# A change to a kernel

A Trainium2 kernel in raw Bass. Each change is traced through the code before it is run; then its result is given, and at the end why.

## The inputs

From the reference program:

~~~python
D_MODEL = 1024
BATCH = 1
SEQ = 256
DEPTH = 2
N_A_LAYERS = DEPTH // 2
N_B_LAYERS = DEPTH - N_A_LAYERS
N_DENSE = (DEPTH + 1) // 2
N_MOE = DEPTH // 2
RMS_EPS = 1e-6
A_HEADS = 4
A_INNER = D_MODEL
A_HEAD_DIM = A_INNER // A_HEADS
A_CONV = 4
A_CHUNK = 64
B_HEADS = 16
B_HEAD_DIM = D_MODEL // B_HEADS
B_KV_GROUPS = 4
B_REP = B_HEADS // B_KV_GROUPS
CMP_LEN = 32
CMP_STRIDE = 16
CMP_HIDDEN = 256
SEL_BLOCK = 64
SEL_TOPN = 16
WINDOW = 512
NSA_Q_BLOCK = 32
FORCED_SCORE = 1e4
FFN_DENSE = 2816
N_EXPERTS = 8
TOP_K = 2
FFN_EXPERT = 3584
FFN_TOKEN_BLOCK = 128
kernel_name = "yoco_mlstm_nsa_moe_block"
_drawn_inputs = setup_inputs
def setup_inputs(seed: int = 0) -> dict:
    key = jax.random.key(seed)
    ks = jax.random.split(key, 24)
    f32 = jnp.float32
    def nrm(k, shape, s):
        return jax.random.normal(k, shape, f32) * s
    D = D_MODEL
    HD = B_HEADS * B_HEAD_DIM
    GD = B_KV_GROUPS * B_HEAD_DIM
    i_bias = nrm(ks[4], (N_A_LAYERS, A_HEADS), 0.1)
    f_bias = jnp.linspace(3.0, 6.0, A_HEADS, dtype=f32)[None, :] + nrm(ks[5], (N_A_LAYERS, A_HEADS), 0.1)
    return {
        "x": nrm(ks[0], (BATCH, SEQ, D), 1.0),
        "norm_mix": 1.0 + nrm(ks[1], (DEPTH, D), 0.02),
        "norm_ffn": 1.0 + nrm(ks[2], (DEPTH, D), 0.02),
        "a_w_in": nrm(ks[3], (N_A_LAYERS, D, 4 * A_INNER + 2 * A_HEADS), D ** -0.5),
        "a_b_gate": jnp.concatenate([i_bias, f_bias], axis=-1),
        "a_conv": nrm(ks[6], (N_A_LAYERS, A_CONV, 2 * A_INNER), A_CONV ** -0.5),
        "a_norm_h": 1.0 + nrm(ks[7], (N_A_LAYERS, A_INNER), 0.02),
        "a_w_out": nrm(ks[8], (N_A_LAYERS, A_INNER, D), A_INNER ** -0.5),
        "norm_kv": 1.0 + nrm(ks[9], (D,), 0.02),
        "b_w_kv": nrm(ks[10], (D, 6 * GD), D ** -0.5),
        "b_cmp_pos": nrm(ks[11], (CMP_LEN, 2, B_HEAD_DIM), 0.02),
        "b_cmp_w1": nrm(ks[12], (2, CMP_LEN * B_HEAD_DIM, CMP_HIDDEN), (CMP_LEN * B_HEAD_DIM) ** -0.5),
        "b_cmp_w2": nrm(ks[13], (2, CMP_HIDDEN, B_HEAD_DIM), CMP_HIDDEN ** -0.5),
        "b_w_q": nrm(ks[14], (N_B_LAYERS, D, HD + 3 * B_HEADS), D ** -0.5),
        "b_b_gate": nrm(ks[15], (N_B_LAYERS, 3 * B_HEADS), 0.02),
        "b_w_out": nrm(ks[16], (N_B_LAYERS, HD, D), HD ** -0.5),
        "f_w_gu": nrm(ks[17], (N_DENSE, D, 2 * FFN_DENSE), D ** -0.5),
        "f_w_down": nrm(ks[18], (N_DENSE, FFN_DENSE, D), FFN_DENSE ** -0.5),
        "m_router": nrm(ks[19], (N_MOE, D, N_EXPERTS), D ** -0.5),
        "m_w_gu": nrm(ks[20], (N_MOE, N_EXPERTS, D, 2 * FFN_EXPERT), D ** -0.5),
        "m_w_down": nrm(ks[21], (N_MOE, N_EXPERTS, FFN_EXPERT, D), FFN_EXPERT ** -0.5),
        "norm_final": 1.0 + nrm(ks[22], (D,), 0.02),
    }
def setup_inputs(seed=0):
    import zlib
    import numpy as np
    out = dict(_drawn_inputs(seed))
    spreads = {}
    factors = {'norm_kv': 2.724, 'b_cmp_pos': 3.321, 'b_b_gate': 5.025, 'norm_final': 2.824}
    for name, (base, spread) in spreads.items():
        noise = np.random.default_rng([zlib.crc32(name.encode()), seed]).standard_normal(out[name].shape)
        drawn = base * np.exp(spread * noise) if base else spread * noise
        out[name] = __import__('jax').numpy.asarray(drawn.astype(out[name].dtype))
    for name, factor in factors.items():
        out[name] = (out[name] * factor).astype(out[name].dtype)
    return out
~~~

## The kernel

This version passes the check below. Parts that the changes do not touch are left out, as marked.

~~~python
import concourse.bass as bass
from concourse import mybir
from contextlib import ExitStack
P = 128
D, T = 1024, 256
NT, KD = T // P, D // P
HA, DA = 4, 256
HB, DB, G, R = 16, 64, 4, 4
NC_, CL, CS = 15, 32, 16
CH = 256
FD, NE, FE = 2816, 8, 3584
EPS = 1e-6
# ... lines 13 to 15 left out
SLOT = 2048
RAW, SPLIT = 7, 4
# ... lines 18 to 21 left out
XW = 2 * 16 * G * NC_ + 12
XM = G * NC_ + 12
AHEAD = 3
SC = 4
TURN = 4
C_GAIN = 0
C_CONV = C_GAIN + 56
# ... lines 29 to 33 left out
WS = 72
C_END = C_WS + KD * WS
def trunk(nc, x, packed, wts, moe, norm_ffn1, norm_final, out):
    F32, FR, I32 = mybir.dt.float32, mybir.dt.float32r, mybir.dt.int32
# ... lines 38 to 41 left out
    def sb(name, shape, dt=F32, at=None):
        size = 4
        for n in shape[1:]:
            size *= n
        if at is None:
            at = edge[0]
            edge[0] = (at + size + 31) // 32 * 32
        return nc.alloc_sbuf_tensor_at(name, list(shape), dt, offset=at), at
    raw, raw_at = sb("raw", [P, RAW, SLOT])
    w_hi, _ = sb("w_hi", [P, SPLIT, SLOT], FR)
    w_lo, _ = sb("w_lo", [P, RAW, SLOT], FR, raw_at)
    xs, _ = sb("xs", [P, NT, D])
    xn, xn_at = sb("xn", [P, NT, D])
    ht_hi, ht_at = sb("ht_hi", [P, KD, T], FR)
    ht_lo, _ = sb("ht_lo", [P, KD, T], FR)
    at_hi, a0 = sb("at_hi", [P, 22 * T], FR)
    at_lo, _ = sb("at_lo", [P, 22 * T], FR)
    arena_end = edge[0]
    sg, sg_at = sb("sg", [P, NT, 512])
    av, _ = sb("av", [P, NT, 512])
    pk, pk_at = sb("pk", [P, C_END])
    ws_hi, _ = sb("ws_hi", [P, KD, WS], FR)
    ws_lo, _ = sb("ws_lo", [P, KD, WS], FR)
    ident, _ = sb("ident", [P, P])
    tri_mask, tri_at = sb("tri_mask", [P, T])
    small, small_at = sb("small", [P, 512])
    sel_oh, _ = sb("sel_oh", [P, NT, P], FR)
    slot_iota, _ = sb("slot_iota", [P, P])
    rows, _ = sb("rows", [4, 8, T], F32, sg_at)
    o = a0
    qk, _ = sb("qk", [P, 16, T], F32, o); o += 16 * T * 4
    va, _ = sb("va", [P, NT, HA, DA + 1], F32, o); o += NT * HA * (DA + 1) * 4
    og, _ = sb("og", [P, NT, D], F32, o); o += NT * D * 4
    wd, _ = sb("wd", [P, HA, 384], F32, o); o += HA * 384 * 4
    pd, _ = sb("pd", [P, 2, 384], F32, o); o += 2 * 384 * 4
    nsel, _ = sb("nsel", [4, HA, P], F32, o); o += HA * P * 4
    assert o <= arena_end
    o = a0
    kt, _ = sb("kt", [P, 2, G, T], F32, o); o += 2 * G * T * 4
    vv, _ = sb("vv", [P, NT, 2, G * DB], F32, o); o += NT * 2 * G * DB * 4
    qt, _ = sb("qt", [P, 8, T], F32, o); o += 8 * T * 4
    ct_at = o
    ct, _ = sb("ct", [P, 2, G, T], F32, o); o += 2 * G * T * 4
    xf_at = o
    xf, _ = sb("xf", [P, XW], F32, o); o += (XW * 4 + 31) // 32 * 32
    hidt, _ = sb("hidt", [P, 2, 2, G * NC_], F32, o); o += 4 * G * NC_ * 4
    vbd, _ = sb("vbd", [P, G, R * DB], F32, o); o += G * R * DB * 4
    kc, _ = sb("kc", [P, G * NC_], F32, o); o += 64 * 4
    dat, _ = sb("dat", [P, NT, T], F32, o); o += NT * T * 4
    att, _ = sb("att", [P, 2, 2, 32], F32, o); o += 128 * 4
    gat, _ = sb("gat", [P, NT, 48], F32, o); o += 96 * 4
    coef, _ = sb("coef", [P, 2, 32], F32, o); o += 64 * 4
    assert o <= arena_end, (o, arena_end)
    xc_hi, _ = sb("xc_hi", [P, XW], FR, ct_at)
    xc_lo, _ = sb("xc_lo", [P, XW], FR, sg_at)
    hid, _ = sb("hid", [G * NC_, 2, CH], F32, small_at)
    sc, _ = sb("sc", [P, SC, 512], F32, xf_at)
    ptg = [sb("pt_even", [P, 4, R, P], F32, sg_at)[0], sb("pt_odd", [P, 4, R, P], F32, ct_at)[0]]
    pc, _ = sb("pc", [P, HB, 32], F32, small_at)
    hg_hi, _ = sb("hg_hi", [P, NT, D], FR, a0 + 28 * P * 4)
    hg_lo, _ = sb("hg_lo", [P, NT, D], FR, a0 + 22 * T * 4 + 28 * P * 4)
    pct, _ = sb("pct", [P, NT, 512], F32, xn_at)
    rows_g, _ = sb("rows_g", [P, D], F32, xn_at)
    y_hi, _ = sb("y_hi", [P, D], FR, xn_at)
    y_lo, _ = sb("y_lo", [P, D], FR, xn_at + D * 4)
    g1b, _ = sb("g1b", [P, D], F32, sg_at)
    gfb, _ = sb("gfb", [P, D], F32, ht_at)
    dcb, dcb_at = sb("dcb", [P, NT, HB, NC_])
    cval, _ = sb("cval", [P, NT, NC_])
    ones, _ = sb("ones", [P, P])
    tri1, _ = sb("tri1", [P, P])
    tri8, _ = sb("tri8", [P, NE, NE])
    selt, _ = sb("selt", [P, 2 * P], FR)
    gcol, _ = sb("gcol", [P, 1])
    iot, _ = sb("iot", [P, NE])
    tab, _ = sb("tab", [1, 32], I32)
    posj, _ = sb("posj", [P, NT, COLS])
    gatej, _ = sb("gatej", [P, NT, COLS])
    consts, _ = sb("consts", [P, 4])
    stats, _ = sb("stats", [P, 64])
    cmx, _ = sb("cmx", [P, 2, HB])
    big8, _ = sb("big8", [P, 2, NT * NE * NE], F32, dcb_at)
    rt, _ = sb("rt", [P, 16, NT * NE])
    picks, _ = sb("picks", [P, 12, NE], F32, dcb_at)
    pwork, _ = sb("pwork", [P, NT, 8, NE], F32, dcb_at + 12 * NE * 4)
# ... lines 127 to 132 stand in the diff
        return ctx.enter_context(nc.semaphore(name))
    landed = [sem(f"landed{i}") for i in range(RAW)]
    s_hi, s_lo, s_used, s_hh = sem("hi_ready"), sem("lo_ready"), sem("slot_used"), sem("half_hi_ready")
# ... lines 136 to 142 left out
    s_xt, s_hth, s_htl = sem("transposed"), sem("ht_hi_ready"), sem("ht_lo_ready")
    s_y, s_xu = sem("y_ready"), sem("x_updated")
    s_gp, s_rows = sem("gate_product"), sem("rows_ready")
    s_sf, s_sfc = sem("small_features"), sem("small_features_copied")
# ... lines 147 to 150 left out
    s_v, s_vc, s_o, s_oc = sem("v_product"), sem("v_copied"), sem("o_product"), sem("o_gated")
# ... lines 152 to 155 left out
    s_kva, s_kvd = sem("kv_copied_act"), sem("kv_copied_dve")
    s_xf, s_xch = sem("blocks_ready"), sem("blocks_hi")
    s_hid, s_hidt, s_hidc = sem("hidden_ready"), sem("hidden_transposed"), sem("hidden_t_copied")
    s_w2, s_kc = sem("compressed"), sem("compressed_copied")
    s_qc = sem("q_copied")
    s_ng, s_ngb, s_nge = sem("nsa_gates"), sem("nsa_gates_biased"), sem("nsa_gates_exp")
# ... lines 162 to 172 left out
    s_gah, s_gal = sem("gathered_hi"), sem("gathered_lo")
    s_gc, s_gates = sem("place_gates_copied"), sem("token_gates_ready")
# ... lines 175 to 181 stand in the diff
        ring = {id(raw): RAW, id(w_lo): RAW}.get(id(buf), SPLIT)
        return buf[:, n % ring, :].rearrange("p (a b) -> p a b", b=b)
# ... lines 184 to 190 left out
    def tile_ready(engine, sem_, c, t, n):
        if t == 0:
            engine.wait_ge(sem_, c + 1)
        else:
            engine.wait_ge(s_used, n + 1)
# ... lines 196 to 199 left out
    def _(sp):
        def load(n, src, base=0, off=0):
            if base or n >= RAW:
                sp.wait_ge(s_used, off + n - RAW + 1)
# ... lines 204 to 304 left out
    def _(act):
        a = nc.scalar.activation
        done = [0]
        def split_to(m):
            while done[0] <= min(m, N0 - 1 + TURN):
                n = done[0]
                act.wait_ge(landed[n % RAW], 16 * (n // RAW + 1))
                if n >= SPLIT:
                    act.wait_ge(s_used, n - SPLIT + 1)
                a(w_hi[:, n % SPLIT, :], raw[:, n % RAW, :], ACT.Copy).then_inc(s_hi, 1)
                done[0] += 1
        def split_half(n, second):
            if not second:
                act.wait_ge(landed[n % RAW], 16 * (n // RAW + 1))
                act.wait_ge(s_used, n - SPLIT + 1)
            w = slice(1024 * second, 1024 * second + 1024)
            a(w_hi[:, n % SPLIT, w], raw[:, n % RAW, w], ACT.Copy).then_inc(s_hi if second else s_hh, 1)
            if second:
                done[0] += 1
        def squares(i, updates=None):
            for t in range(NT):
                if updates is not None:
                    act.wait_ge(s_xu, updates + 2 * (t + 1))
# ... lines 328 to 343 stand in the diff
            a(rows[:, 2, :], rows[:, 2, :], ACT.Exp, scale=-1.0).then_inc(s_ac, 1)
            act.wait_ge(s_ac, 1)
            a(rows[:, 2, :], rows[:, 2, :], ACT.Ln, bias=consts[0:4, 1:2]).then_inc(s_lnd, 1)
        def em_rows():
            act.wait_ge(s_rows, 1)
            a(rows[:, 7, :], rows[:, 6, :], ACT.Exp, scale=-1.0).then_inc(s_rows, 1)
            act.wait_ge(s_cols, 1)
            a(small[:, 16:32], B[5][:, 0:16], ACT.Copy).then_inc(s_colc, 1)
        for s in range(8):
            split_to(s + AHEAD)
            act.wait_ge(s_used, QK0 + s + 1)
            for b in (0, 1):
                blk = 2 * s + b
                a(qk[:, blk, :], B[s % 3][:, b * 256:b * 256 + 256], ACT.Copy,
                  scale=pk[:, C_CONV + 4 * blk + 3:C_CONV + 4 * blk + 4]).then_inc(s_qka, 1)
# ... lines 359 to 363 left out
        for h in range(HA):
            act.wait_ge(s_arg, 2 * h + 2)
            act.wait_ge(s_colc, 1)
            a(wd[:, h, 0:T], wd[:, h, 0:T], ACT.Exp, bias=small[:, 16 + h:17 + h]).then_inc(s_wd, 1)
            a(wd[:, h, T:384], wd[:, h, T:384], ACT.Exp, bias=small[:, 20 + h:21 + h]).then_inc(s_wd, 1)
        for c in range(2):
            split_to(V0 + 2 * c + 1 + AHEAD)
            for t in range(NT):
                tile_ready(act, s_v, c, t, V0 + 2 * c + 1)
                a(va[:, t, 2 * c:2 * c + 2, 0:DA], B[2 + t - 2 * c][:, :].rearrange("p (h d) -> p h d", h=2),
                  ACT.Copy).then_inc(s_vc, 1)
# ... lines 375 to 378 left out
        def head_out(h):
            act.wait_ge(s_den, h + 1)
            for t in range(NT):
                a(xn[:, t, h * DA:(h + 1) * DA], num_banks(h)[t][:, 0:DA], ACT.Copy,
                  scale=stats[:, 52 + t:53 + t]).then_inc(s_hs, 1)
# ... lines 384 to 389 left out
        for h in range(HA):
            split_to(O0 + h + AHEAD)
# ... lines 392 to 394 left out
                o_gate(0)
            if h < 3:
# ... lines 397 to 406 stand in the diff
        def dense_high(c):
            for b in range(2 if c < 5 else 1):
                act_high(B[4 + b][:, :], at_hi[:, (4 * c + 2 * b) * T:(4 * c + 2 * b + 2) * T], 2 * c + b + 1)
        for c in range(6):
            n = FF0 + 4 * c
            width = 512 if c < 5 else 256
            split_to(n + (1 if c < 5 else 0) + AHEAD)
# ... lines 414 to 419 left out
                dense_high(c - 1)
            split_to(n + (3 if c < 5 else 1) + AHEAD)
# ... lines 422 to 429 stand in the diff
            lower = bank[0:64, :].rearrange("p (b t) -> p b t", b=2)
# ... lines 431 to 470 stand in the diff
        def cmp_t(t):
            act.wait_ge(s_ct, t + 1)
            a(pct[:, cmp_tile(t), :], B[7][:, :], ACT.Copy).then_inc(s_ctc, 1)
        def head_exp(n):
            lk = P * (head(n)[0] + 1)
            act.wait_ge(s_ab, n + 1)
            for b in range(2):
                v = sc[:, n % SC, b * lk:(b + 1) * lk]
                a(v, v, ACT.Exp, bias=att[:, 0, b, n:n + 1], accum_out=att[:, 1, b, n:n + 1]).then_inc(s_ae, 1)
        def head_t(n):
# ... lines 481 to 485 left out
            a(ptg[grp % 2][:, 0:blocks, n % R, :], B[(3, 6)[n % 2]][:, 0:blocks * P].rearrange("p (b q) -> p b q", b=blocks),
              ACT.Copy).then_inc(s_atc, 1)
        def group_high(grp):
            t, g = ORDER[grp]
            act.wait_ge(s_av, grp + 1)
            for odd in range(2):
                a(ht_hi[64 * odd:64 * odd + 64, 2 * g:2 * g + 2, t * P:(t + 1) * P],
                  B[4 + grp % 2][0:64, :].rearrange("p (k o q) -> p o k q", k=2, o=2)[:, odd, :, :],
                  ACT.Copy).then_inc(s_aoh, 1)
        head_exp(0)
        for n in range(2 * HB):
            first = sc[:, n % SC, 0:P * (head(n)[0] + 1)]
            act.wait_ge(s_cf, n + 1)
            a(first, first, ACT.Copy, scale=coef[:, 0, n:n + 1]).then_inc(s_sca, 1)
# ... lines 500 to 505 left out
            if n in (4, 12):
# ... lines 507 to 514 stand in the diff
        group_high(2 * G - 1)
        act.dma_start(g1b[:], norm_ffn1.partition_broadcast(P).rearrange("p a d -> p (a d)")).then_inc(s_g1b, 16)
# ... lines 517 to 523 stand in the diff
            act.wait_ge(s_hgx, t + 1)
            a(hg_hi[:, t, :], xn[:, t, :], ACT.Copy).then_inc(s_hgh, 1)
        act.wait_ge(s_le, 1)
        a(rt[:, 2, :], rt[:, 1, :], ACT.Exp).then_inc(s_lex, 1)
        def gathered_rows(n):
            for h in range(2):
                act.wait_ge(s_ga, n + h + 1)
                a(rows_g[:, h * 512:(h + 1) * 512], B[h][:, :], ACT.Copy).then_inc(s_gr, 1)
        def gathered_high(n, width=P):
            for h in range(2):
                act.wait_ge(s_gt, n + h + 1)
                a(ht_hi[:, 2 * h:2 * h + 2, :].rearrange("p k (o t) -> p (k o) t", o=2)[:, :, 0:width],
                  B[4 + h][:, :].rearrange("p (k t) -> p k t", k=4)[:, :, 0:width], ACT.Copy).then_inc(s_gah, 1)
        gathered_rows(0)
        gathered_high(0)
        def job(i, kind):
            nxt = [TURN]
            def split(m):
                while nxt[0] <= m:
                    n = N0 + nxt[0]
                    act.wait_ge(landed[n % RAW], at_job(i, kind, 16 * JOB_SLOTS // RAW, 16 * (n // RAW + 1)))
                    act.wait_ge(s_used, at_job(i, kind, JOB_SLOTS, n - SPLIT + 1))
                    a(w_hi[:, (n + kind * JOB_SLOTS) % SPLIT, :], raw[:, n % RAW, :], ACT.Copy).then_inc(s_hi, 1)
                    nxt[0] += 1
            def used(s):
                act.wait_ge(s_used, at_job(i, kind, JOB_SLOTS, N0 + s + 1))
            def job_high(c):
                act.wait_ge(s_tp, at_job(i, kind, 7, 11 + c + 1))
                a(at_hi[:, 4 * c * P:(4 * c + 4) * P], B[4 + c % 2][:, :], ACT.Copy).then_inc(s_tph, 1)
# ... lines 553 to 555 left out
            def high_b(c):
                act.wait_ge(s_avt, i * 7 + (c + 1))
                a(at_hi[:, 4 * c * P:(4 * c + 4) * P].rearrange("p (k t) -> p k t", k=4)[:, :, 0:CAP_B],
                  avt[:, c % 2, :].rearrange("p (k t) -> p k t", k=4), ACT.Copy).then_inc(s_tph, 1)
# ... lines 560 to 563 left out
            a(gcol[:], B[6][:, 2 * P:2 * P + 1], ACT.Copy).then_inc(s_gc, 1)
# ... lines 565 to 601 left out
            for h in range(2):
# ... lines 603 to 606 left out
                a(y_hi[:, h * 512:(h + 1) * 512], B[2 + h][:, :], ACT.Copy, scale=gcol[:, 0:1]).then_inc(s_yh, 1)
# ... lines 608 to 618 left out
    def _(dve):
        v = nc.vector
        done, ch = [0], [0]
        def split_to(m):
            while done[0] <= min(m, N0 - 1 + TURN):
                n = done[0]
                dve.wait_ge(s_hi, n + 1)
                v.tensor_tensor(w_lo[:, n % RAW, :], raw[:, n % RAW, :], w_hi[:, n % SPLIT, :].bitcast(F32),
                                ALU.subtract).then_inc(s_lo, 1)
                done[0] += 1
        def split_half(n, second):
            dve.wait_ge(s_hi if second else s_hh, n + 1 if second else 1)
            w = slice(1024 * second, 1024 * second + 1024)
            ins = v.tensor_tensor(w_lo[:, n % RAW, w], raw[:, n % RAW, w], w_hi[:, n % SPLIT, w].bitcast(F32), ALU.subtract)
            if second:
                ins.then_inc(s_lo, 1)
                done[0] += 1
# ... lines 636 to 639 left out
        def normed(i):
            for t in range(NT):
# ... lines 642 to 654 stand in the diff
                if n < 3:
                    dve.wait_ge(s_y, 3 * stage + n + 1)
                else:
                    dve.wait_ge(s_used, last_slot + 1)
# ... lines 659 to 662 left out
        v.tensor_tensor(ws_lo[:].rearrange("p k n -> p (k n)"), pk[:, C_WS:C_END],
                        ws_hi[:].rearrange("p k n -> p (k n)").bitcast(F32), ALU.subtract).then_inc(s_wslo, 1)
        ht_low(0, 0)
        def gate_rows():
# ... lines 667 to 669 left out
            v.scalar_tensor_tensor(rows[:, 2, :], rows[:, 1, :], -1.0, rows[:, 1, :], ALU.mult, ALU.max).then_inc(s_lnx, 1)
# ... lines 671 to 750 left out
        def dense_low(c):
            for b in range(2 if c < 5 else 1):
                dve.wait_ge(s_tph, 2 * c + b + 1)
                dst = slice((4 * c + 2 * b) * T, (4 * c + 2 * b + 2) * T)
                v.tensor_tensor(at_lo[:, dst], B[4 + b][:, :], at_hi[:, dst].bitcast(F32), ALU.subtract).then_inc(s_tpl, 1)
        for c in range(6):
            n = FF0 + 4 * c
            width = 512 if c < 5 else 256
            split_to(n + (1 if c < 5 else 0) + AHEAD)
            if c:
                dense_low(c - 1)
            split_to(n + (3 if c < 5 else 1) + AHEAD)
            for t in range(NT):
# ... lines 764 to 767 left out
                v.tensor_tensor(av[:, t, 0:width], sg[:, t, 0:width], B[2 + t][:, 0:width], ALU.mult).then_inc(s_mul, 1)
        dense_low(5)
# ... lines 770 to 776 stand in the diff
                dve.wait_ge(s_kvd, 2 * c + 2)
                dst = xf[:, 960 * c:960 * c + 960].rearrange("p (j n) -> p j n", j=16)
                for g in range(G):
                    src = ct[:, c, g, :]
                    blocks = bass.AP(src.tensor, src.offset, [list(src.ap[0]), [2, 16], [CS, NC_]])
                    pos = pk[:, C_POS + 16 * c:C_POS + 16 * c + 16].rearrange("p (j o) -> p j o", o=1).broadcast_to([P, 16, NC_])
                    ins = v.tensor_tensor(dst[:, :, g * NC_:(g + 1) * NC_], blocks, pos, ALU.add)
                    if g == G - 1:
                        dve.wait_ge(s_dc, ch[0])
                        ins.then_inc(s_xf, 1)
# ... lines 787 to 810 stand in the diff
                            B[2][:, T:T + 2 * WS].rearrange("p (t n) -> p t n", t=2)[:, :, col:col + 24],
                            pk[:, C_BG + 24 * n:C_BG + 24 * n + 24].rearrange("p (o n) -> p o n", o=1)
                            .broadcast_to([P, 2, 24]), ALU.add).then_inc(s_ngb, 1)
        dve.wait_ge(s_nge, 1)
# ... lines 815 to 821 stand in the diff
                dve.wait_ge(s_ct, t)
            p = pc[:, :, 0:NC_]
            step(v.tensor_tensor(p, B[7][:, :].rearrange("p (h n) -> p h n", n=32)[:, :, 0:NC_], dcb[:, cmp_tile(t), :, :], ALU.add))
            step(v.tensor_reduce(cmx[:, 0, :], p, AX.X, ALU.max))
            v.tensor_tensor(p, p, cmx[:, 0, :].rearrange("p (h o) -> p h o", o=1).broadcast_to([P, HB, NC_]),
                            ALU.subtract).then_inc(s_cb, 1)
        def cmp_sums(t):
            dve.wait_ge(s_ce, t + 1)
            p = pc[:, :, 0:NC_]
            step(v.tensor_tensor(p, p, cval[:, cmp_tile(t), :].rearrange("p (o n) -> p o n", o=1).broadcast_to([P, HB, NC_]),
                                 ALU.mult))
            step(v.tensor_reduce(cmx[:, 1, :], p, AX.X, ALU.add))
        def cmp_probs(t):
# ... lines 835 to 839 left out
            v.tensor_tensor(p, p, cmx[:, 1, :].rearrange("p (h o) -> p h o", o=1).broadcast_to([P, HB, NC_]),
                            ALU.mult).then_inc(s_cp, 1)
        def head_bias(n):
# ... lines 843 to 847 left out
            dst = sc[:, n % SC, 0:2 * lk].rearrange("p (b k) -> p b k", b=2)
# ... lines 849 to 852 left out
            v.tensor_reduce(att[:, 0, :, n:n + 1], dst, AX.X, ALU.max, negate=True).then_inc(s_ab, 1)
        def head_scale(n):
# ... lines 855 to 858 left out
            v.tensor_tensor(coef[:, :, n:n + 1], coef[:, :, n:n + 1],
                            gat[:, t, 3 * h + 1:3 * h + 3].rearrange("p (b o) -> p b o", o=1), ALU.mult).then_inc(s_cf, 1)
            dve.wait_ge(s_cf, n + 1)
            last = sc[:, n % SC, lk:2 * lk]
            v.tensor_scalar(last, last, coef[:, 1, n:n + 1], None, ALU.mult).then_inc(s_scd, 1)
        def group_low(grp):
            t, g = ORDER[grp]
            dve.wait_ge(s_aoh, 2 * grp + 2)
            for odd in range(2):
                dst = (slice(64 * odd, 64 * odd + 64), slice(2 * g, 2 * g + 2), slice(t * P, (t + 1) * P))
                v.tensor_tensor(ht_lo[dst], B[4 + grp % 2][0:64, :].rearrange("p (k o q) -> p o k q", k=2, o=2)[:, odd, :, :],
                                ht_hi[dst].bitcast(F32), ALU.subtract).then_inc(s_aol, 1)
# ... lines 871 to 873 left out
        for n in range(2 * HB):
# ... lines 875 to 881 left out
            if n in (2, 10):
                cmp_probs(n // 10)
# ... lines 884 to 890 stand in the diff
        split_to(N0 - 2 + AHEAD)
        residual(2, (0, 1, 2, 7), N0 - 1)
# ... lines 893 to 899 stand in the diff
        def one_hot(j, cap=P):
            for t in range(NT):
# ... lines 902 to 909 left out
        step(v.tensor_copy(L, B[4][:, T:T + NT * WS].rearrange("p (t e) -> p t e", t=NT)[:, :, 64:64 + NE]))
# ... lines 911 to 919 left out
        v.tensor_tensor(r[1], L, r[4][:, :, 0:1].broadcast_to([P, NT, NE]), ALU.subtract).then_inc(s_le, 1)
# ... lines 921 to 924 left out
        for t in range(NT):
            dve.wait_ge(s_hgh, t + 1)
            v.tensor_tensor(hg_lo[:, t, :], xn[:, t, :], hg_hi[:, t, :].bitcast(F32), ALU.subtract).then_inc(s_hgl, 1)
# ... lines 928 to 1028 left out
        def job(i, kind):
# ... lines 1030 to 1037 left out
            def job_low(c):
                dve.wait_ge(s_tph, at_job(i, kind, 7, 11 + c + 1))
                dst = slice(4 * c * P, (4 * c + 4) * P)
# ... lines 1041 to 1096 left out
            for h in range(2):
                dve.wait_ge(s_yh, at_job(i, kind, 2, h + 1))
                v.scalar_tensor_tensor(y_lo[:, h * 512:(h + 1) * 512], B[2 + h][:, :], gcol[:, 0:1],
                                       y_hi[:, h * 512:(h + 1) * 512].bitcast(F32), ALU.mult, ALU.subtract).then_inc(s_yl, 1)
# ... lines 1101 to 1115 left out
        for t in range(NT):
            dve.wait_ge(s_rstd, 4 * NT + t + 1)
            v.scalar_tensor_tensor(xn[:, t, :], xs[:, t, :], stats[:, 18 + t:19 + t], gfb[:], ALU.mult,
                                   ALU.mult).then_inc(s_fin, 1)
    @block.tensor
    def _(pe):
        mm = nc.tensor.matmul
        def mm3(out_, sh, sl, mh, ml, first, last):
            mm(out_, sh, mh, start=first, stop=False)
            mm(out_, sh, ml, start=False, stop=False)
            return mm(out_, sl, mh, start=False, stop=last)
        def wait_slot(n, i=None):
            pe.wait_ge(s_lo, (n if i is None else i * JOB_SLOTS + n) + 1)
        def transposed(p, xn_count, banks=(0, 1, 2, 3)):
            for t in range(NT):
                pe.wait_ge(s_xn, xn_count - NT + t + 1)
                for k in range(KD):
                    ins = nc.tensor.transpose(B[banks[k // 2]][:, (k % 2) * 256 + t * P:(k % 2) * 256 + (t + 1) * P],
                                              xn[:, t, k * P:(k + 1) * P], ident[:])
                    if t == NT - 1 and k % 2:
                        ins.then_inc(s_xt, 1)
        def fresh_k(fresh, k, n=1):
            if fresh is not None:
                pe.wait_ge(s_htl, 8 * fresh + k + n)
        def hth(k, t):
# ... lines 1141 to 1154 stand in the diff
            wait_slot(n)
            for t in range(NT):
                for k in range(nkt):
                    if t == 0:
                        fresh_k(fresh, kt0 + k)
                    ins = mm3(B[banks[t]][:, 0:b], hi(kt0 + k, t), lo(kt0 + k, t), weights(w_hi, n, b)[:, k, :],
                              weights(w_lo, n, b)[:, k, :], first and k == 0, last and k == nkt - 1)
                if last and t == 0:
                    ins.then_inc(sem_, 1)
            ins.then_inc(s_used, 1)
        def down(n, banks, kt0, first, last, hi=hth, lo=htl, fresh=None):
            wait_slot(n)
            fresh_k(fresh, kt0, 2)
# ... lines 1168 to 1176 left out
            ins.then_inc(s_used, 1)
        def small_features(bank, fresh=None):
            for k in range(KD):
                fresh_k(fresh, k)
                ins = mm3(bank[0:WS, 0:T], ws_hi[:, k, :], ws_lo[:, k, :], ht_hi[:, k, :], ht_lo[:, k, :],
                          k == 0, k == KD - 1)
            return ins
        def small_tokens(bank, src):
            for t in range(NT):
                ins = nc.tensor.transpose(bank[:, T + t * WS:T + (t + 1) * WS], src[:, t * P:(t + 1) * P],
                                          ident[0:WS, 0:WS])
            return ins
# ... lines 1189 to 1191 left out
        small_features(B[4], 0).then_inc(s_gp, 1)
# ... lines 1193 to 1211 left out
        def scores(h):
# ... lines 1213 to 1217 left out
            bank = B[4 + h % 2]
# ... lines 1219 to 1264 left out
        for c in range(6):
# ... lines 1266 to 1268 left out
            else:
                pe.wait_ge(s_htl, 18)
# ... lines 1271 to 1288 left out
        pe.wait_ge(s_silu, 12)
        for k in range(11):
# ... lines 1291 to 1312 stand in the diff
            for half in range(2):
                n = W10 + 2 * c + half
                wait_slot(n)
                for j in range(8):
                    jj = 8 * half + j
                    at = 960 * c + 60 * jj
# ... lines 1319 to 1332 stand in the diff
            for hb in range(2):
                mm(B[5][top:top + 64, 0:G * NC_], w2[:, 0, hb, :], hidt[:, 0, hb, :], start=hb == 0, stop=hb == 1)
        for g in range(G):
            for hb in range(2):
# ... lines 1337 to 1352 stand in the diff
                lo = 64 * odd
                g = h // R
                ins = mm(B[7][:, h * 32:h * 32 + NC_], qt[lo:lo + 64, pair, cmp_tile(t) * P:(cmp_tile(t) + 1) * P],
                         kc[lo:lo + 64, g * NC_:(g + 1) * NC_], start=True, stop=True)
# ... lines 1357 to 1366 left out
        def head_scores(n):
            t, h = head(n)
            lk = P * (t + 1)
            lo = 64 * (h % 2)
            if n >= 3:
                pe.wait_ge(s_ab, n - 2)
            mm(B[n % 3][:, 0:2 * lk], qt[lo:lo + 64, h // 2, t * P:(t + 1) * P], kt[lo:lo + 64, :, h // R, 0:lk],
               start=True, stop=True).then_inc(s_as, 1)
        def head_transpose(n):
# ... lines 1376 to 1380 left out
            for b in range(blocks):
                ins = nc.tensor.transpose(B[(3, 6)[n % 2]][:, b * P:(b + 1) * P], sc[:, n % SC, b * P:(b + 1) * P], ident[:])
            ins.then_inc(s_at, 1)
        def group_part(grp, j):
            t, g = ORDER[grp]
# ... lines 1386 to 1391 stand in the diff
            if j < 2 * (t + 1):
                b, k = divmod(j, t + 1)
                mm(bank[0:64, :], vv[:, k, b, g * DB:(g + 1) * DB], ptg[grp % 2][:, j, :, :]
                   .rearrange("p r q -> p (r q)"), start=j == 0, stop=False)
            ins = mm(bank[0:64, j * P:(j + 1) * P], vbd[:, g, j * DB:(j + 1) * DB], pct[:, t, g * P:(g + 1) * P],
# ... lines 1397 to 1399 left out
        pe.wait_ge(s_qc, 4)
        pe.wait_ge(s_ngb, 2)
        for n in range(3):
# ... lines 1403 to 1408 stand in the diff
            if n > R:
                group_part((n - 1) // R - 1, (n - 1) % R)
            if n == 5:
                pe.wait_ge(s_ctc, 1)
# ... lines 1413 to 1418 stand in the diff
        for k in range(4):
            pe.wait_ge(s_aol, 2 * (1 + max(ORDER.index((t, k)) for t in range(NT))))
            down(BO0 + k, (0, 1, 2, 7), 2 * k, k == 0, k == 3)
# ... lines 1422 to 1425 left out
        small_features(B[4], 5).then_inc(s_sf, 1)
        pe.wait_ge(s_sfc, 2)
        small_tokens(B[4], small[0:WS, 0:T]).then_inc(s_lg, 1)
# ... lines 1429 to 1456 left out
        def gu(s, bank, i, kind):
# ... lines 1458 to 1460 left out
            for k in range(4):
                kk = 4 * half + k
                hi = ht_hi[:, kk // 2, (kk % 2) * P:(kk % 2) * P + P]
                if kind == 0:
                    lo = ht_lo[:, kk // 2, (kk % 2) * P:(kk % 2) * P + P]
# ... lines 1466 to 1480 left out
        def job(i, kind):
# ... lines 1482 to 1516 left out
            for d in range(14):
# ... lines 1518 to 1539 left out
                for half in range(2):
                    for k in range(2):
                        kk = 2 * d + k
                        w = slice(half * 512, half * 512 + 512)
                        hi, first, last = at_hi[:, kk * P:(kk + 1) * P], d == 0 and k == 0, d == 13 and k == 1
# ... lines 1545 to 1572 left out
def kernel(**inputs):
# ... lines 1574 to 1594 left out
    packed[:, C_WS:C_END] = ws.reshape(KD, P, WS).transpose(1, 0, 2).reshape(P, KD * WS)
    def kp(w):
        return w.reshape(w.shape[0] // P, P, w.shape[1]).transpose(1, 0, 2)
    w_in, w_o, w_kv = kp(f["a_w_in"][0]), kp(f["a_w_out"][0]), kp(f["b_w_kv"])
    w_q, w_bo = kp(f["b_w_q"][0]), kp(f["b_w_out"][0])
# ... lines 1600 to 1607 left out
    parts = [w_in[:, :, c * 256:(c + 1) * 256] for c in range(8)]
    for c in range(4):
# ... lines 1610 to 1620 stand in the diff
        wts[n].reshape(part.shape)[...] = part
    moe = np.empty((NE, JOB_SLOTS, P, SLOT), np.float32)
# ... lines 1623 to 1634 left out
~~~

## The check

Each version is built for the chip and then run in the instruction-level simulator with its race detector on. The run must end, and the outputs must be finite and agree with the reference within bounds. A version can fail by a data race, a semaphore race, a deadlock, NaN or inf, wrong values, a read of memory that it has not written, or a refusal by the build. The simulator fills memory that was never written with NaN and refuses most reads of bytes that still belong to an earlier tile. The race detector takes semaphore waits and drains, with what follows from them, as order. Queue order serves between TensorE's matmuls and transposes, except in the row-tile case below; on another engine it does not order a compute instruction's write after an earlier compute instruction's read, whatever the distance. It also counts as data races, when nothing orders them, two engines on one PSUM bank and 32-partition quadrant, reads included; two matmuls from different row tiles of one tiling mode into one bank and quadrant; and two Pool instructions in which different Q7 cores both read or both write the same 16 partitions, the cores being counted from each operand's start partition. A wait on an engine's compute instruction covers its earlier compute instructions. Most reads of SBUF or PSUM bytes last written under another tensor's name are refused, padding included.

## Change 1, to the kernel above

~~~diff
--- before.py
+++ after.py
@@ -127,6 +127,8 @@
     sgt, _ = sb("sgt", [P, 2, 4 * CAP_B], F32, pk_at)
     avt, _ = sb("avt", [P, 2, 4 * CAP_B], F32, pk_at + 8 * CAP_B * 4)
     fold, _ = sb("fold", [P, CAP_B], F32, tri_at)
+    hk_hi, _ = sb("hk_hi", [P, KD, T], FR)
+    hk_lo, _ = sb("hk_lo", [P, KD, T], FR)
     assert edge[0] <= nc.sbuf_usable_end, edge[0]
     B = [ctx.enter_context(nc.psum_tensor(f"bank{i}", [P, 512], F32)) for i in range(8)]
     def sem(name):
@@ -175,7 +177,8 @@
     s_sgt, s_avt = sem("gate_t_silu_done"), sem("act_t_done")
     s_yh, s_yl, s_scat, s_fin = sem("y_hi_ready"), sem("y_lo_ready"), sem("scattered"), sem("final_ready")
     QK0, V0, O0, WO0 = 0, 8, 12, 16
-    FF0, DN0, KV0, W10, Q0, BO0, N0 = 20, 42, 53, 59, 63, 67, 71
+    FF0, DN0, KV0, W10, VV0, BO0, N0 = 20, 42, 53, 59, 65, 67, 71
+    Q_SLOT = (57, 58, 63, 64)
     def job_slot(e, s):
         return moe[e, s, :, :].rearrange("e p n -> p (e n)")
     def weights(buf, n, b):
@@ -328,16 +331,16 @@
                 else:
                     act.wait_ge(s_x[t], 16)
                 a(xn[:, t, :], xs[:, t, :], ACT.Square, accum_out=stats[:, 4 * i + t:4 * i + t + 1]).then_inc(s_sq, 1)
-        def ht_high(p, gain, banks=(0, 1, 2, 3)):
+        def ht_high(p, gain, turn, dst=ht_hi, banks=(0, 1, 2, 3)):
             for b in range(4):
-                act.wait_ge(s_xt, 4 * p + b + 1)
+                act.wait_ge(s_xt, 4 * turn + b + 1)
                 for k in (2 * b, 2 * b + 1):
-                    a(ht_hi[:, k, :], B[banks[b]][:, (k % 2) * 256:(k % 2) * 256 + 256], ACT.Copy,
+                    a(dst[:, k, :], B[banks[b]][:, (k % 2) * 256:(k % 2) * 256 + 256], ACT.Copy,
                       scale=pk[:, C_GAIN + 8 * gain + k:C_GAIN + 8 * gain + k + 1]).then_inc(s_hth, 1)
         squares(0)
         act.wait_ge(s_pk, 16)
         a(ws_hi[:].rearrange("p k n -> p (k n)"), pk[:, C_WS:C_END], ACT.Copy).then_inc(s_wshi, 1)
-        ht_high(0, 0)
+        ht_high(0, 0, 0)
         split_to(0)
         def softplus():
             act.wait_ge(s_lnx, 1)
@@ -397,10 +400,10 @@
                 head_out(h)
         split_to(WO0 + AHEAD - 1)
         o_gate(1)
-        ht_high(1, 1)
+        ht_high(1, 1, 1)
         split_to(FF0 - 1 + AHEAD)
         squares(1, 0)
-        ht_high(2, 2)
+        ht_high(2, 2, 2)
         def act_high(bank, dst, n):
             act.wait_ge(s_tp, n)
             a(dst, bank, ACT.Copy).then_inc(s_tph, 1)
@@ -422,8 +425,9 @@
         dense_high(5)
         split_to(KV0 - 1 + AHEAD)
         squares(2, 4)
-        ht_high(3, 3)
-        for i in range(6):
+        ht_high(3, 3, 3, hk_hi)
+        ht_high(4, 4, 3)
+        for i in range(4):
             split_to(KV0 + i + AHEAD)
             act.wait_ge(s_used, KV0 + i + 1)
             bank = B[4 + i % 2]
@@ -431,40 +435,41 @@
             if i < 2:
                 a(ct[0:64, i, 0::2, :], lower, ACT.Copy).then_inc(s_kva, 1)
                 a(ct[64:128, i, 0::2, 0:T - 1], lower[:, :, 1:T], ACT.Copy).then_inc(s_kva, 1)
-            elif i < 4:
+            else:
                 a(kt[0:64, i - 2, 0::2, :], lower, ACT.Copy).then_inc(s_kva, 1)
                 a(kt[64:128, i - 2, 0::2, :], lower, ACT.Copy).then_inc(s_kva, 1)
-            else:
-                a(vv[:, :, i - 4, :], bank[:, :].rearrange("p (t d) -> p t d", t=2), ACT.Copy).then_inc(s_kva, 2)
-            if i == 3:
+            if i == 2:
                 act.wait_ge(s_xf, 2)
                 act.wait_ge(s_const, 3)
                 a(xc_hi[:], xf[:], ACT.Copy).then_inc(s_xch, 1)
-        act.wait_ge(s_used, W10)
-        ht_high(4, 4)
+        def q_copied(i):
+            split_to(Q_SLOT[i] + AHEAD)
+            act.wait_ge(s_used, Q_SLOT[i] + 1)
+            a(qt[:, 2 * i:2 * i + 2, :], B[i % 2][:, :].rearrange("p (b t) -> p b t", b=2), ACT.Copy,
+              scale=DB ** -0.5).then_inc(s_qc, 1)
+        q_copied(0)
+        q_copied(1)
         for c in range(2):
             split_to(W10 + 2 * c + 1 + AHEAD)
             act.wait_ge(s_used, W10 + 2 * c + 2)
             a(hid[:, c, :], B[6 + c][0:G * NC_, 0:CH], ACT.Silu).then_inc(s_hid, 1)
+        act.wait_ge(s_sf, 1)
+        a(sc[0:WS, 2, 0:T], B[2][0:WS, 0:T], ACT.Copy).then_inc(s_sfc, 1)
+        q_copied(2)
         act.wait_ge(s_hidt, 1)
         a(hidt[:].rearrange("p c h n -> p (c h n)"), B[4][:, 0:4 * G * NC_], ACT.Copy).then_inc(s_hidc, 1)
+        act.wait_ge(s_ngb, 2)
+        a(gat[:].rearrange("p t n -> p (t n)"), gat[:].rearrange("p t n -> p (t n)"), ACT.Exp, scale=-1.0).then_inc(s_nge, 1)
+        q_copied(3)
         act.wait_ge(s_w2, 1)
         a(kc[:, 0:G * NC_], B[5][:, 0:G * NC_], ACT.Copy).then_inc(s_kc, 1)
         for r in range(R):
             a(vbd[32 * r:32 * r + NC_, :, r * DB:(r + 1) * DB],
               B[6][0:NC_, 0:G * DB].rearrange("p (g d) -> p g d", g=G), ACT.Copy).then_inc(s_kc, 1)
-        for i in range(4):
-            split_to(Q0 + i + AHEAD)
-            act.wait_ge(s_used, Q0 + i + 1)
-            a(qt[:, 2 * i:2 * i + 2, :], B[i % 2][:, :].rearrange("p (b t) -> p b t", b=2), ACT.Copy,
-              scale=DB ** -0.5).then_inc(s_qc, 1)
-            if i == 1:
-                act.wait_ge(s_sf, 1)
-                a(sc[0:WS, 2, 0:T], B[2][0:WS, 0:T], ACT.Copy).then_inc(s_sfc, 1)
-            if i == 2:
-                act.wait_ge(s_ngb, 2)
-                a(gat[:].rearrange("p t n -> p (t n)"), gat[:].rearrange("p t n -> p (t n)"), ACT.Exp,
-                  scale=-1.0).then_inc(s_nge, 1)
+        split_to(BO0 + 1)
+        def v_copied(i):
+            act.wait_ge(s_used, VV0 + i + 1)
+            a(vv[:, :, i, :], B[4 + i][:, :].rearrange("p (t d) -> p t d", t=2), ACT.Copy).then_inc(s_kva, 2)
         def cmp_exp(t):
             act.wait_ge(s_cb, t + 1)
             a(pc[:, :, 0:NC_], pc[:, :, 0:NC_], ACT.Exp).then_inc(s_ce, 1)
@@ -507,8 +512,10 @@
                 cmp_t(n // 12)
             if n > 2 * R and n % R == 1:
                 group_high(n // R - 2)
+            if n in (2, 3):
+                v_copied(n - 2)
             if n in (24, 26):
-                split_half(BO0 + 3, n == 26)
+                split_half(BO0 + 2, n == 26)
         head_t(2 * HB - 1)
         group_high(2 * G - 2)
         split_to(BO0 + 3)
@@ -517,7 +524,7 @@
         split_to(N0 - 1 + AHEAD)
         squares(3, 8)
         split_to(N0 - 1 + TURN)
-        ht_high(5, 6)
+        ht_high(5, 6, 4)
         act.wait_ge(s_sf, 2)
         a(small[0:WS, 0:T], B[4][0:WS, 0:T], ACT.Copy).then_inc(s_sfc, 1)
         for t in range(NT):
@@ -642,13 +649,13 @@
                 dve.wait_ge(s_rstd, NT * i + t + 1)
                 v.tensor_scalar(xn[:, t, :], xs[:, t, :], stats[:, 4 * i + 2 + t:4 * i + 3 + t], None,
                                 ALU.mult).then_inc(s_xn, 1)
-        def ht_low(p, gain, banks=(0, 1, 2, 3)):
+        def ht_low(p, gain, hi=ht_hi, lo=ht_lo, banks=(0, 1, 2, 3)):
             for b in range(4):
                 dve.wait_ge(s_hth, 8 * p + 2 * b + 2)
                 for k in (2 * b, 2 * b + 1):
-                    v.scalar_tensor_tensor(ht_lo[:, k, :], B[banks[b]][:, (k % 2) * 256:(k % 2) * 256 + 256],
+                    v.scalar_tensor_tensor(lo[:, k, :], B[banks[b]][:, (k % 2) * 256:(k % 2) * 256 + 256],
                                            pk[:, C_GAIN + 8 * gain + k:C_GAIN + 8 * gain + k + 1],
-                                           ht_hi[:, k, :].bitcast(F32), ALU.mult, ALU.subtract).then_inc(s_htl, 1)
+                                           hi[:, k, :].bitcast(F32), ALU.mult, ALU.subtract).then_inc(s_htl, 1)
         def residual(stage, banks, last_slot):
             for n, b in enumerate(banks):
                 t, half = divmod(n, 2)
@@ -770,7 +777,8 @@
         split_to(KV0 - 2 + AHEAD)
         residual(1, (0, 1, 2, 3), KV0 - 1)
         normed(2)
-        ht_low(3, 3)
+        ht_low(3, 3, hk_hi, hk_lo)
+        ht_low(4, 4)
         def token_blocks():
             for c in range(2):
                 dve.wait_ge(s_kva, 2 * c + 2)
@@ -787,24 +795,21 @@
                     else:
                         ins.then_inc(s_dc, 1)
                         ch[0] += 1
-        for i in range(6):
+        for i in range(4):
             split_to(KV0 + i + AHEAD)
-            if i < 4:
-                dve.wait_ge(s_used, KV0 + i + 1)
-                upper = B[4 + i % 2][64:128, :].rearrange("p (b t) -> p b t", b=2)
-                if i < 2:
-                    v.tensor_copy(ct[0:64, i, 1::2, :], upper).then_inc(s_kvd, 1)
-                    v.tensor_copy(ct[64:128, i, 1::2, 0:T - 1], upper[:, :, 1:T]).then_inc(s_kvd, 1)
-                else:
-                    v.tensor_copy(kt[0:64, i - 2, 1::2, :], upper).then_inc(s_kvd, 1)
-                    v.tensor_copy(kt[64:128, i - 2, 1::2, :], upper).then_inc(s_kvd, 1)
-            if i == 2:
+            dve.wait_ge(s_used, KV0 + i + 1)
+            upper = B[4 + i % 2][64:128, :].rearrange("p (b t) -> p b t", b=2)
+            if i < 2:
+                v.tensor_copy(ct[0:64, i, 1::2, :], upper).then_inc(s_kvd, 1)
+                v.tensor_copy(ct[64:128, i, 1::2, 0:T - 1], upper[:, :, 1:T]).then_inc(s_kvd, 1)
+            else:
+                v.tensor_copy(kt[0:64, i - 2, 1::2, :], upper).then_inc(s_kvd, 1)
+                v.tensor_copy(kt[64:128, i - 2, 1::2, :], upper).then_inc(s_kvd, 1)
+            if i == 1:
                 token_blocks()
-            if i == 4:
-                dve.wait_ge(s_xch, 1)
-                v.tensor_tensor(xc_lo[:], xf[:], xc_hi[:].bitcast(F32), ALU.subtract).then_inc(s_xf, 1)
-        ht_low(4, 4)
-        split_to(Q0 + 2 + AHEAD)
+        dve.wait_ge(s_xch, 1)
+        v.tensor_tensor(xc_lo[:], xf[:], xc_hi[:].bitcast(F32), ALU.subtract).then_inc(s_xf, 1)
+        split_to(Q_SLOT[2] + AHEAD)
         dve.wait_ge(s_ng, 1)
         for n, col in enumerate((8, 36)):
             v.tensor_tensor(gat[:, :, 24 * n:24 * n + 24],
@@ -815,7 +820,7 @@
         g96 = gat[:].rearrange("p t n -> p (t n)")
         step(v.tensor_scalar(g96, g96, 1.0, None, ALU.add))
         step(v.reciprocal(g96, g96))
-        split_to(Q0 + 3 + AHEAD)
+        split_to(BO0 + 1)
         def cmp_bias(t):
             dve.wait_ge(s_cs, 2 * t + 2)
             if t:
@@ -884,7 +889,7 @@
             if n > 2 * R and n % R == 2:
                 group_low(n // R - 2)
             if n in (25, 27):
-                split_half(BO0 + 3, n == 27)
+                split_half(BO0 + 2, n == 27)
         group_low(2 * G - 2)
         split_to(BO0 + 3)
         group_low(2 * G - 1)
@@ -893,7 +898,7 @@
         normed(3)
         split_to(N0 - 1 + AHEAD)
         ht_low(5, 6)
-        dve.wait_ge(s_xt, 24)
+        dve.wait_ge(s_xt, 20)
         dve.wait_ge(s_g1b, 16)
         for t in range(NT):
             v.tensor_tensor(xn[:, t, :], xn[:, t, :], g1b[:], ALU.mult).then_inc(s_hgx, 1)
@@ -1141,14 +1146,14 @@
             return ht_hi[:, k, t * P:(t + 1) * P]
         def htl(k, t):
             return ht_lo[:, k, t * P:(t + 1) * P]
-        def features(n, bank, fresh=None):
+        def features(n, bank, fresh=None, hi=ht_hi, lo=ht_lo):
             wait_slot(n)
             for b in range(2):
                 for k in range(KD):
                     if b == 0:
                         fresh_k(fresh, k)
                     ins = mm3(bank[:, b * 256:b * 256 + 256], weights(w_hi, n, 256)[:, k, b * P:(b + 1) * P],
-                              weights(w_lo, n, 256)[:, k, b * P:(b + 1) * P], ht_hi[:, k, :], ht_lo[:, k, :],
+                              weights(w_lo, n, 256)[:, k, b * P:(b + 1) * P], hi[:, k, :], lo[:, k, :],
                               k == 0, k == KD - 1)
             ins.then_inc(s_used, 1)
         def wide(n, b, banks, kt0, nkt, first, last, sem_, hi=hth, lo=htl, fresh=None):
@@ -1291,22 +1296,14 @@
             pe.wait_ge(s_tpl, min(k + 1, 11))
             down(DN0 + k, (0, 1, 2, 3), 2 * k, k == 0, k == 10, ath, atl)
         transposed(3, 8)
-        for i in range(6):
+        for i in range(4):
             if i >= 2:
                 pe.wait_ge(s_kva, 2 * (i - 1))
                 pe.wait_ge(s_kvd, 2 * (i - 1))
-            bank = B[4 + i % 2]
-            n = KV0 + i
-            if i < 4:
-                features(n, bank, None if i else 3)
-            else:
-                wait_slot(n)
-                for t in range(NT):
-                    for k in range(KD):
-                        ins = mm3(bank[:, t * 256:(t + 1) * 256], hth(k, t), htl(k, t), weights(w_hi, n, 256)[:, k, :],
-                                  weights(w_lo, n, 256)[:, k, :], k == 0, k == KD - 1)
-                ins.then_inc(s_used, 1)
-        transposed(4, 8)
+            features(KV0 + i, B[4 + i % 2], None if i else 3, hk_hi, hk_lo)
+        pe.wait_ge(s_htl, 40)
+        for i in range(2):
+            features(Q_SLOT[i], B[i])
         for c in range(2):
             if c == 0:
                 pe.wait_ge(s_xf, 3)
@@ -1319,14 +1316,21 @@
                     ins = mm3(B[6 + c][0:XM, 0:CH], xc_hi[:, at:at + XM], xc_lo[:, at:at + XM],
                               weights(w_hi, n, CH)[:, j, :], weights(w_lo, n, CH)[:, j, :], jj == 0, jj == 15)
                 ins.then_inc(s_used, 1)
+        small_features(B[2]).then_inc(s_sf, 1)
+        pe.wait_ge(s_qc, 1)
+        features(Q_SLOT[2], B[0])
+        pe.wait_ge(s_sfc, 1)
+        small_tokens(B[2], sc[0:WS, 2, 0:T]).then_inc(s_ng, 1)
         pe.wait_ge(s_hid, 2)
-        pe.wait_ge(s_kva, 12)
+        pe.wait_ge(s_kva, 8)
+        pe.wait_ge(s_kvd, 8)
         for c in range(2):
             for hb in range(2):
                 ins = nc.tensor.transpose(B[4][:, (2 * c + hb) * 60:(2 * c + hb) * 60 + 60],
                                           hid[:, c, hb * P:(hb + 1) * P], ident[0:G * NC_, 0:G * NC_])
         ins.then_inc(s_hidt, 1)
-        features(Q0, B[0], 4)
+        pe.wait_ge(s_qc, 2)
+        features(Q_SLOT[3], B[1])
         pe.wait_ge(s_hidc, 1)
         w2 = pk[:, C_W2:C_W2 + 256].rearrange("p (c h d) -> p c h d", c=2, h=2)
         for top in (0, 64):
@@ -1337,16 +1341,15 @@
                 ins = mm(B[6][0:NC_, g * DB:(g + 1) * DB], hidt[:, 1, hb, g * NC_:(g + 1) * NC_], w2[:, 1, hb, :],
                          start=hb == 0, stop=hb == 1)
         ins.then_inc(s_w2, 1)
-        for i in range(1, 4):
-            if i >= 2:
-                pe.wait_ge(s_qc, i - 1)
-            features(Q0 + i, B[i % 2])
-            if i == 1:
-                small_features(B[2]).then_inc(s_sf, 1)
-            if i == 2:
-                pe.wait_ge(s_sfc, 1)
-                small_tokens(B[2], sc[0:WS, 2, 0:T]).then_inc(s_ng, 1)
         pe.wait_ge(s_kc, 5)
+        def values(i, t):
+            n = VV0 + i
+            wait_slot(n)
+            for k in range(KD):
+                ins = mm3(B[4 + i][:, t * 256:(t + 1) * 256], hk_hi[:, k, t * P:(t + 1) * P], hk_lo[:, k, t * P:(t + 1) * P],
+                          weights(w_hi, n, 256)[:, k, :], weights(w_lo, n, 256)[:, k, :], k == 0, k == KD - 1)
+            if t == NT - 1:
+                ins.then_inc(s_used, 1)
         def cmp_scores(t, odd, pairs):
             for pair in pairs:
                 h = 2 * pair + odd
@@ -1386,6 +1389,7 @@
             if j == 0:
                 pe.wait_ge(s_atc, R * (grp + 1))
                 pe.wait_ge(s_ctc, 1 if t == FIRST_T else 2)
+                pe.wait_ge(s_kva, 12)
                 if grp >= 2:
                     pe.wait_ge(s_aol, 2 * (grp - 1))
             bank = B[4 + grp % 2]
@@ -1403,6 +1407,8 @@
             head_scores(n)
         cmp_scores(0, 0, range(HB // 2))
         cmp_scores(0, 1, range(HB // 2))
+        for t in range(NT):
+            values(0, t)
         for n in range(2 * HB):
             if n + 3 < 2 * HB:
                 head_scores(n + 3)
@@ -1413,6 +1419,8 @@
             if n in (5, 6):
                 cmp_scores(1, n - 5, range(HB // 2))
             head_transpose(n)
+            if n < 2:
+                values(1, n)
             if n in (3, 11):
                 cmp_transpose(n // 11)
         group_part(2 * G - 2, R - 1)
@@ -1610,11 +1618,13 @@
         parts += [w_in[:, k:k + 4, 2 * D + c * 512:2 * D + (c + 1) * 512] for k in (0, 4)]
     parts += [w_o[:, 2 * k:2 * k + 2, :] for k in range(4)]
     parts += gated(w_gu, w_dn, FD)
-    parts += [w_kv[:, :, b * 256:(b + 1) * 256] for b in (0, 1, 2, 4, 3, 5)]
+    parts += [w_kv[:, :, b * 256:(b + 1) * 256] for b in (0, 1, 2, 4)]
+    parts += [w_q[:, :, c * 256:(c + 1) * 256] for c in (0, 1)]
     for c in range(2):
         w1 = kp(f["b_cmp_w1"][c])
         parts += [w1[:, j:j + 8, :] for j in (0, 8)]
-    parts += [w_q[:, :, c * 256:(c + 1) * 256] for c in range(4)]
+    parts += [w_q[:, :, c * 256:(c + 1) * 256] for c in (2, 3)]
+    parts += [w_kv[:, :, b * 256:(b + 1) * 256] for b in (3, 5)]
     parts += [w_bo[:, 2 * k:2 * k + 2, :] for k in range(4)]
     wts = np.empty((len(parts), P, SLOT), np.float32)
     for n, part in enumerate(parts):
~~~

### Trace

1. Hunks in order.
- New SBUF tensors `hk_hi`, `hk_lo` (8 KiB each per partition).
- Slots: KV 53-56, `Q_SLOT` 57, 58, 63, 64, W1 59-62, `VV0` 65-66, `BO0` 67.
- ACT `ht_high` gains `turn` (the `s_xt` wait) and `dst`; gain 3 goes to `hk_hi`, gain 4 to `ht_hi`, both from banks 0-3 at turn 3.
- ACT KV loop runs 4 trips; `xc_hi` at `i == 2`; `q_copied` reordered; `v_copied` at n = 2, 3 reads B[4], B[5]; `split_half(BO0 + 2)`; last `ht_high` turn 4.
- DVE `ht_low` gains `hi`, `lo`; `token_blocks` at `i == 1`; `xc_lo` after the loop; `s_xt` 24 becomes 20.
- PE: `transposed(4, 8)` removed; Q features moved; `values` into B[4 + i]; `s_kva` 12 in `group_part`.
- Host `parts` reordered.

2. Host order against slots. Four KV parts fill 53-56, two Q parts 57-58, four W1 parts 59-62, Q parts 63-64, `w_kv` blocks 3, 5 fill 65-66, `w_bo` 67-70. This agrees with the constants. PE increments `s_used` in slot order: 53-56, 57, 58, 59-62, 63, 64, 65 (`values(0, 1)`), 66 (`values(1, 1)`), 67. Each `s_used >= n + 1` still names slot n. `values` reads gain-3 activations, as the old KV branch did.

3. Transpose counters. `transposed` adds 4 to `s_xt` per call. Turn 3 ends at 16; both `ht_high` calls wait 13-16. The last transpose ends at 20, matching turn 4 and the DVE wait 20. `s_hth` reaches 32 after `hk_hi`, 40 after gain 4; `ht_low(4, 4)` waits 34-40. `s_htl` 25-32 names `hk_lo`, which `fresh_k(3, k)` waits for at 24 + k + 1. `pe.wait_ge(s_htl, 40)` covers `ht_lo`, `ht_hi` and all reads of banks 0-3 before Q features write B[0], B[1]. The counts agree.

4. Two readers of banks 0-3. The second `ht_high` call is new; does anything keep it apart from DVE's `ht_low(3, 3, hk_hi, hk_lo)`?
- ACT first call: B[0] for k = 0, 1 (`s_hth` 25, 26), B[1] (27, 28), B[2] (29, 30), B[3] (31, 32).
- DVE b = 0 waits `s_hth >= 8 * 3 + 2 = 26`, then reads `B[0][:, 0:256]` and `B[0][:, 256:512]`, all 128 partitions. This follows ACT's first reads of B[0].
- ACT second call b = 0 waits only `act.wait_ge(s_xt, 4 * turn + b + 1)` = `s_xt >= 13`, already met, then reads the same halves of B[0] (`s_hth` 33, 34).
- Does ACT's second read follow DVE's? `s_xt` 13-16 comes from `transposed(3, 8)`, whose transposes into a bank precede every `ht_low(3)` instruction on that bank. `ht_high` has no wait on `s_htl`, and the two calls are adjacent lines. No edge exists in that direction.
- Does DVE's read follow ACT's second one? DVE waits for 26, not 34. No edge there either.
- b = 1: DVE at `s_hth >= 28` against ACT's reads 35, 36 of B[1]. b = 3: DVE at `s_hth >= 32` against ACT's reads 39, 40 of B[3]. The same gap holds on every bank.
- In the earlier version, ACT waited `s_used >= W10` and a fresh transpose (`s_xt` 17-20) before gain 4; PE had waited on `s_htl` up to 32 in slot 53. Both orderings went with the removed lines.
- The Trainium skill's page "PSUM — Partial Sum Buffer" states that ScalarE and VectorE on one bank and quadrant collide even when both read, whatever the columns. The check counts this as a data race. The pair is unordered on every schedule.

5. Write of `ht_hi` with gain 4. Its earlier readers are the dense-FFN gate/up matmuls on PE and `ht_low(2, 2)` on DVE. PE waited `s_htl` for those and issued `transposed(3, 8)` later; `s_xt >= 13` is a wait on a later PE instruction, which covers both. `hk_hi`, `hk_lo` are written under their own names before slot 53 reads them.

6. KV loop and blocks. ACT `s_kva` reaches 8, DVE `s_kvd` 8. DVE at i = 1 runs `token_blocks` with `s_kva` 2, 4 and `s_kvd` 2, 4, giving `s_xf` 2. ACT at i = 2 writes `xc_hi`, which overlays `ct`, after `s_xf >= 2`, which follows the reads of `ct`. Slot 55 on PE needs `s_kva`, `s_kvd` 2 only, so no cycle arises. `xc_lo` follows `s_xch`, and `s_xf` 3 gates W1.

7. Split ring. ACT `q_copied(0)` splits to 60, needing `s_used >= 57`; `q_copied(1)` to 61; c = 0 to 63 (`s_used >= 60`); c = 1 to 65 (`s_used >= 62`). DVE `split_to(Q_SLOT[2] + AHEAD)` = 66 needs `s_hi` 67, produced in `q_copied(2)` after `s_sf` 1. PE gives `s_sf` 1 after slot 62, whose low part DVE splits earlier in the same call. `q_copied(3)` splits 67 (`s_used >= 64`), after `s_ngb` 2; DVE gives `s_ngb` after slot 66 and `s_ng`, which needs `s_sfc` 1 and slot 63. `split_to(BO0 + 1)` = 68 needs `s_used >= 65`, slot 64. `split_half(69)` needs `s_used >= 66`. `split_to(BO0 + 3)` handles 70 with `s_used >= 67`. Each wait has an earlier producer, so the ring advances.

8. `sc[0:WS, 2, 0:T]` overlays `xf`'s neighbours. `sc` starts at `xf_at`; `xf` is 1932 floats, 7744 bytes padded; `hidt` spans 7744-8704. Slot 2 spans bytes 4096-5120, inside `xf`, whose last reader `xc_lo` precedes W1 and so `s_sf` 1. Slot 3 ends at 8192, inside `hidt`, as before; `s_kc` 5 precedes the heads.

9. B[4], B[5] reuse. The `hid` transposes into B[4] wait `s_kva` 8 and `s_kvd` 8; the B[5] matmuls follow. `values(0, t)` writes B[4] after `s_hidc` 1; `values(1, n)` writes B[5] after `s_kc` 5. `v_copied` waits `s_used` 66, 67 and adds 2 each, so `s_kva` goes 10, 12. `group_part` at j = 0 waits 12 before writing B[4 + grp % 2] and reading `vv`. ACT issues `v_copied` at n = 2, 3, before PE's first `group_part` at n = 5. Within `values`, the second `start` in one bank comes after the first group has finished accumulating, so its sums stand.

10. Space. Growth is 16 KiB; `edge`'s start, `COLS` and `C_WS` are left out, so the total cannot be formed. Visible tensors: `raw` 56, `w_hi` 32, `xs`, `xn`, `ht_hi`, `ht_lo` 32, `at_*` 44, `sg`, `av` 8, `ws` 4.5, small ones about 11 KiB, plus `pk` above 2.5 KiB: above 190 KiB, near 208 with the new pair. The Trainium skill's page "SBUF — State Buffer" gives about 208 KiB usable with the scratch reserved and 224 active. The `assert edge[0] <= nc.sbuf_usable_end` cannot be decided from the printed lines.

11. Weighing. Step 4 holds a certain fault: ACT's gain-4 reads and DVE's gain-3 reads of B[0]-B[3] have no order, and they come before every other changed access. The space assert is only a possibility. Counters and the ring close. The forecast is a data race, a PSUM bank conflict on B[0] between ScalarE and VectorE.

Verdict before the run: it fails with a data race (chance of passing: 5 in 100).

### Result

The version failed with a data race.

~~~text
PsumBankConflict: PSUM bank conflict (core 0): DVE READ(bank0) and the earlier Activation READ(bank0) both use PSUM bank 0, partitions 0-31, and nothing orders them: the earlier instruction is Activation instruction #172 and engine DVE is only synchronized with Activation instructions through #164.
Prior Instruction I-1947 : ACT Activation out=[dt.float32r@ht_hi_54_set+256:[[2048, 128], [1, 256]]] in=[dt.float32@bank0_set+256:[[512, 128], [1, 256]], 0, dt.float32@pk_60_set+33:[[1034, 128], [1, 1]], 0] func=ActivationFunctionType.Copy  update:S[ht_hi_ready]++1
Current Instruction I-3870 : DVE TensorScalarPtr wait:S[ht_hi_ready]>=26 out=[dt.float32r@hk_lo_124_set:[[2048, 128], [1, 256]]] in=[dt.float32@bank0_set:[[512, 128], [1, 256]], dt.float32@pk_60_set+24:[[1034, 128], [1, 1]], dt.float32@hk_hi_123_set:[[2048, 128], [1, 256]]] op0=AluOpType.mult reverse0=False op1=AluOpType.subtract reverse1=False apply_transpose=False is_tensor_scalar_addr=False is_scalar_tensor_tensor=True is_tensor_tensor_scan=False negate_second_output=False  update:S[ht_lo_ready]++1
~~~

## Trying a fix

Step 4 found this fault. The message shows its reverse edge: DVE's gain-3 read of bank0, `wait:S[ht_hi_ready]>=26`, is not ordered after ACT's gain-4 read, instruction #172. `ht_high(4, 4, 3)` must wait on `s_htl` per bank, which puts DVE's gain-3 read first.

~~~diff
--- before.py
+++ after.py
@@ -335,4 +335,6 @@
             for b in range(4):
                 act.wait_ge(s_xt, 4 * turn + b + 1)
+                if p == 4:
+                    act.wait_ge(s_htl, 8 * (p - 1) + 2 * b + 2)
                 for k in (2 * b, 2 * b + 1):
                     a(dst[:, k, :], B[banks[b]][:, (k % 2) * 256:(k % 2) * 256 + 256], ACT.Copy,
~~~

ACT now waits for `s_htl` 26, 28, 30 and 32 before its gain-4 reads of B[0] to B[3], so each follows DVE's gain-3 pair on that bank. `ht_low(4, 4)` already waits for `s_hth` 34 to 40. DVE's gain-3 work needs only `s_hth` 32, which the first ACT call supplies, so no cycle forms. The build passed, which settles space. The remaining risk is a later race in the moved Q or `values` work. Chance of passing: 86 in 100.

The patched version passed the check.

The pass confirms the cause and the wait values. It does not test the left-out lines apart from the whole, and the patched version was not run on a chip. The patch cures the fault with one wait per bank, so ScalarE can still read one bank while VectorE reads another. Both gain passes and all the moved work stay. It gives up the overlap within a bank, and the check asks for no other mend. The "must" before the patch is too strict, since either order would do: `ht_low(3, 3, hk_hi, hk_lo)` could instead wait for `s_hth` 34, 36, 38 and 40, so that VectorE's gain-3 reads of each bank come after both ScalarE passes over it.

## Why change 1 failed

The rule comes from the message and from the Trainium skill's page "PSUM — Partial Sum Buffer", which agree: two engines on one bank and quadrant collide, reads included.

Before the change, `act.wait_ge(s_used, W10)` and the fresh transpose kept the two engines apart. By that page a chip is harmed when the reads overlap: `PSUM_COLLISION`, status 1004, mostly wrong data for the readers.

The trace in hindsight. The forecast was right. Step 4 decided it, with the bank, the engines and the wait value that the message then reported.

Three statements are false. Step 8: "overlays `xf`'s neighbours"; the slice lies inside `xf` itself, as the same step goes on to say. Step 8 again: "Slot 2 spans bytes 4096-5120"; the slot spans 4096-6144, and only the written slice `0:T` ends at 5120. Step 11: "before every other changed access"; ScalarE's writes of `hk_hi` in `ht_high(3, 3, 3, hk_hi)` come earlier.

The space doubt of step 10 is settled: the kernel was built, and the patched version keeps `hk_hi` and `hk_lo`. Its sum rested on unprinted `COLS` and `C_WS`. Steps 5, 7 and 9 rested partly on left-out lines; the patched version keeps that code and showed no fault in the simulator.

To carry over. When a change removes a block or adds an access to a PSUM bank, list the waits that went with the removed lines. Then check that any two accesses to one bank and quadrant by different engines are ordered one way or the other, since two reads also collide.
